# A change to a kernel

A Trainium2 kernel in raw Bass. Each change is traced through the code before it is run; then its result is given, and at the end why.

## The inputs

From the reference program:

~~~python
D_MODEL = 1024
BATCH = 1
SEQ = 1024
DEPTH = 1
ML_H = 4
ML_HD = D_MODEL // 8
ML_W = ML_H * ML_HD
ML_CONV = 4
ML_CHUNK = 64
ATT_H = 8
ATT_KV = 2
ATT_HD = 64
ATT_W = ATT_H * ATT_HD
WINDOW = 128
ATT_BLOCK = WINDOW
ROPE_THETA = 10000.0
MIX_W = ML_W + ATT_W
IN_COLS = 4 * ML_W + 2 * ML_H + ATT_W + 2 * ATT_KV * ATT_HD
D_FF = 2816
FFN_CONV = 3
N_MOD = 6
RMS_EPS = 1e-6
HEAD_DIM = 64
N_Q_HEADS = 8
N_KV_HEADS = 2
Q_PER_KV = N_Q_HEADS // N_KV_HEADS
ATTN_WIDTH = N_Q_HEADS * HEAD_DIM
KV_WIDTH = N_KV_HEADS * HEAD_DIM
ROPE_PAIRS = HEAD_DIM // 4
Q_BLOCK = 128
POOL_WINDOWS = (2, 4, 8, 16)
N_POOL_GROUPS = len(POOL_WINDOWS)
POOL_WIDTH = D_MODEL - ATTN_WIDTH
POOL_GROUP_DIM = POOL_WIDTH // N_POOL_GROUPS
MIX_WIDTH = ATTN_WIDTH + POOL_WIDTH
IN_WIDTH = ATTN_WIDTH + 2 * KV_WIDTH + POOL_WIDTH
D_FF_2 = ((8 * D_MODEL // 3 + 255) // 256) * 256
GRID_W = 64
EPS = 1e-6
_drawn_inputs = setup_inputs
def setup_inputs(seed=0):
    out = dict(first_inputs(seed))
    for name, value in second_inputs(seed + 1).items():
        if name != "x":
            out[name + "_2"] = value
    return out
def setup_inputs(seed=0):
    import zlib
    import numpy as np
    out = dict(_drawn_inputs(seed))
    spreads = {}
    factors = {'pre_mix_g': 3.751,
     'ml_conv_b': 8.0,
     'ml_i_b': 200.0,
     'ml_norm_g': 7.46,
     'attn_sinks': 8.0,
     'attn_norm_g': 4.042,
     'post_mix_g': 3.787,
     'pre_ffn_g': 2.773,
     'ffn_conv_b': 6.994,
     'post_ffn_g': 3.962,
     'norm1_g_2': 2.774,
     'q_norm_g_2': 8.0,
     'k_norm_g_2': 8.0,
     'pool_b_2': 6.442,
     'pool_scale_2': 3.127,
     'norm2_g_2': 7.709}
    for name, (base, spread) in spreads.items():
        noise = np.random.default_rng([zlib.crc32(name.encode()), seed]).standard_normal(out[name].shape)
        drawn = base * np.exp(spread * noise) if base else spread * noise
        out[name] = __import__('jax').numpy.asarray(drawn.astype(out[name].dtype))
    for name, factor in factors.items():
        out[name] = (out[name] * factor).astype(out[name].dtype)
    return out
~~~

## The kernel

This version passes the check below. Parts that the changes do not touch are left out, as marked.

~~~python
import math
from contextlib import ExitStack
import concourse.bass as bass
from concourse import mybir
F32 = mybir.dt.float32
F32R = mybir.dt.float32r
ALU = mybir.AluOpType
ACT = mybir.ActivationFunctionType
AX = mybir.AxisListType
P = 128
D = 1024
T = 1024
DK = D // P
NB = T // P
HALF = 512
FF = 2816
FT = FF // P
ML_H = 4
ML_W = ML_H * P
GATE_COL = 4 * ML_W
EPS = 1e-6
NEG = -1e30
SC = 0.125
RING = 4
RAW = 2
# ... lines 26 to 29 left out
T_FF = T_OUT + DK
T_IN2 = T_FF + 4
# ... lines 32 to 48 left out
    def __init__(self, off, i=None, per=0):
        self.off, self.i, self.per = off, i, per
# ... lines 51 to 54 left out
    def half(self, mul=1, add=0):
        return At(self.off // 2, self.i, self.per // 2).val(mul, add)
# ... lines 57 to 66 left out
class Chain:
    def __init__(self, eng, sem, start):
        self.eng, self.sem, self.n, self.box = eng, sem, start[0], start
    def step(self, ins):
        ins.then_inc(self.sem, 1)
        self.n += 1
        self.box[0] = self.n
    def wait(self, back=0):
        if self.n - back > 0:
            self.eng.wait_ge(self.sem, self.n - back)
    def link(self, ins):
        self.step(ins)
        self.wait()
def block_kernel(nc, a, out):
    ctx = ExitStack()
    with ctx:
        def sb(name, shape, dt=F32):
            return ctx.enter_context(nc.sbuf_tensor(name, shape, dt))
        sems, cleared = {}, []
        def sem(name):
            if name not in sems:
                sems[name] = cleared.pop() if cleared else ctx.enter_context(nc.semaphore(name))
            return sems[name]
# ... lines 90 to 97 left out
        par = sb("par", [P, 384])
        mod = sb("mod", [P, 48])
        coef = sb("coef", [P, 48])
# ... lines 101 to 107 stand in the diff
        with nc.sbuf_tensor("selF", [P, ML_H, P], F32) as select_rows, nc.sbuf_tensor("bandR", [P, 2, 2 * P], F32R) as bandR, \
             nc.sbuf_tensor("gateR", [P, 2, DK, 64], F32R) as gateR, nc.sbuf_tensor("gateF", [P, DK, 64], F32) as gateF:
            pass
        selF = select_rows[0:ML_H, :, :]
        shared = sb("shared", [P, 2560])
        raw = sb("raw", [P, RAW, D])
        with nc.sbuf_tensor("row_hi", [P, RING * D], F32) as row_hi:
            pass
        whi = sb("whi", [P, RING, D], F32R)
        with nc.sbuf_tensor("row_lo", [P, RING * D], F32) as row_lo:
            pass
        wlo = sb("wlo", [P, RING, D], F32R)
# ... lines 120 to 125 left out
        cbuf = sb("cbuf", [P, 4, T])
# ... lines 127 to 147 left out
        x_park = nc.dram_tensor("x_park", (P, DK, T), F32, kind="Internal").ap()
        spill = nc.dram_tensor("spill", (P, 6, T), F32, kind="Internal").ap()
        q_parts = nc.dram_tensor("query_parts", (P, NB, 4, 2, P), F32, kind="Internal").ap()
        loaded = [sem("weights_loaded0"), sem("weights_loaded1")]
        hi_done, lo_done = sem("weights_hi"), sem("weights_lo")
# ... lines 153 to 157 left out
        def load(sp, w, src):
            sp.wait_ge(hi_done, w.val(add=1))
            sp.wait_ge(lo_done, w.val(add=1))
            dst = raw[:, w.off % RAW, :]
# ... lines 162 to 175 stand in the diff
            if part == 0:
                act.wait_ge(gate, n)
            else:
                act.wait_ge(used, w.val(add=1))
            nc.scalar.activation(whi[:, w.off % RING, cols_], raw[:, w.off % RAW, cols_], ACT.Copy)\
              .then_inc(done if part == 0 else hi_done, 1)
        def split_lo_half(dve, w, part, ready, n, done):
            cols_ = slice(part * HALF, (part + 1) * HALF)
            if part == 0:
                dve.wait_ge(ready, n)
            else:
                dve.wait_ge(hi_done, w.val(add=1 + RAW))
            nc.vector.tensor_tensor(wlo[:, w.off % RING, cols_], raw[:, w.off % RAW, cols_],
                                    whi[:, w.off % RING, cols_].bitcast(F32), ALU.subtract)\
              .then_inc(done if part == 0 else lo_done, 1)
        def multiplied(eng, w):
            eng.wait_ge(used, w.val(add=1 + RING))
# ... lines 193 to 213 left out
        def product(pe, acc, w):
            s = w.off % RING
            pe.wait_ge(lo_done, w.val(add=1 + RAW))
# ... lines 217 to 225 left out
        def half(h):
            return slice(h * HALF, (h + 1) * HALF)
        def product_by_tiles(pe, acc, w, between, passed=None):
            s = w.off % RING
            pe.wait_ge(lo_done, w.val(add=1 + RAW))
# ... lines 231 to 289 left out
        par_in = ar(68, 3, P)
        band = gateF[:, :, :].rearrange("p a b -> p (a b)").rearrange("p (b k) -> p b k", b=2)
        csil, sinks, qg, kg = small[:, 0:8], small[:, 8:16], small[:, 16:17], small[:, 17:18]
        qg_scaled = coef[:, 36:37]
        gbias, eps, sinks_in, csig = small[:, 18:19], small[:, 19:20], small[:, 24:32], small[:, 32:40]
        s_par, s_small, s_c = sem("params_loaded"), sem("small_loaded"), sem("c_loaded")
# ... lines 296 to 321 left out
        class Norm:
# ... lines 323 to 338 left out
            def act_rstd(self, act, r):
                nc.scalar.activation(self.rstd[r], self.sums[r], ACT.Ln, bias=eps, scale=1.0 / D).then_inc(self.log_done, 1)
                act.wait_ge(self.log_done, r + 1)
                nc.scalar.activation(self.rstd[r], self.rstd[r], ACT.Exp, scale=-0.5).then_inc(self.rstd_done, 1)
            def act(self, act):
# ... lines 344 to 353 left out
                for k in range(DK):
                    act.wait_ge(self.scaled, last * DK + k + 1)
                    if self.shift is None:
                        ins = nc.scalar.activation(hhi[:, k, :], cbuf[:, k % 2, :], ACT.Copy)
                    else:
                        ins = nc.scalar.activation(hhi[:, k, :], cbuf[:, k % 2, :], ACT.Identity, bias=self.shift(k))
                    ins.then_inc(self.op_hi, 1)
                if self.park:
                    act.wait_ge(self.parked, 16)
            def pe(self, pe):
                if self.rounds == 2:
                    for k in range(DK):
                        pe.wait_ge(self.sq_done, k + 1)
                        sum_squares(self.sums[1], cbuf[:, k % 2, :], k == 0, k == DK - 1).then_inc(self.sum_done, 1)
            def pe_pair(self, pe, w, u0):
                pair_products(pe, w, self.op_lo, u0)
            def dve(self, dve):
                src, y, last = self.src, self.y, self.rounds - 1
# ... lines 372 to 385 left out
                for k in range(DK + 1):
# ... lines 387 to 392 left out
                    if k >= 1:
                        j = k - 1
                        dve.wait_ge(self.op_hi, j + 1)
                        if self.shift is None:
                            ins = nc.vector.tensor_tensor(hlo[:, j, :], cbuf[:, j % 2, :],
                                                          hhi[:, j, :].bitcast(F32), ALU.subtract)
                        else:
                            ins = nc.vector.scalar_tensor_tensor(
                                out=hlo[:, j, :], in0=cbuf[:, j % 2, :], scalar=self.shift(j),
                                in1=hhi[:, j, :].bitcast(F32), op0=ALU.add, op1=ALU.subtract)
                        ins.then_inc(self.op_lo, 1)
                if self.park:
                    dve.wait_ge(self.parked, 16)
        norm_mix = Norm("norm_mix", xt, lambda k: coef_col(0, k), lambda k: mod[:, k:k + 1], given=x_sums)
        with nc.Block("setup") as block:
# ... lines 408 to 414 stand in the diff
                def select(view, pattern, base, mult, fill=1.0, op=ALU.not_equal):
                    ch.link(nc.gpsimd.affine_select(out=view, in_=view, compare_op=op, fill=fill, base=base,
                                                    pattern=pattern, channel_multiplier=mult))
                select(identF[:, :], [[-1, P]], 0, 1)
                select(causal[:, :], [[1, P]], 0, -1, fill=NEG, op=ALU.is_ge)
# ... lines 420 to 429 stand in the diff
                ch.link(nc.gpsimd.memset(band[:, 0, 0:P], NEG))
                nc.gpsimd.memset(small[:, 20:21], 0.0).then_inc(consts, 1)
            @block.sync
            def _(sp):
# ... lines 434 to 441 left out
                    if n >= len(ada_slots):
                        sp.wait_ge(ada_added, n - len(ada_slots) + 1)
                    ada_load(n)
# ... lines 445 to 454 stand in the diff
                for g in range(2):
                    src = a["w_in"][0].rearrange("(k p) c -> p k c", p=P)[:, :, GATE_COL + 4 * g:GATE_COL + 4 * g + 4]
                    sp.dma_start(gateF[:, :, 32 * g:32 * g + 4], src).then_inc(gate_loaded, 16)
                for w in range(RAW, 4):
                    load(sp, At(w), tile_source(At(w)))
            @block.tensor
            def _(pe):
                pe.sem_inc(used, RING)
                pe.wait_ge(s_pool, 10)
                pe.wait_ge(s_c, 16)
                nc.tensor.transpose(c_turned, c_in, identF[0:DK, 0:DK]).then_inc(c_done, 1)
# ... lines 466 to 470 left out
                def turn(k):
                    if k >= 2:
                        pe.wait_ge(x_copied, k - 1)
                    for b in range(NB):
                        if k == 0 and b % 4 == 0:
                            pe.wait_ge(s_x[b // 4], 16)
                        mm = nc.tensor.transpose(down[k % 2][:, b * P:(b + 1) * P], xin[:, b, k * P:(k + 1) * P],
                                                 identF[:, :])
                    mm.then_inc(x_turned, 1)
# ... lines 480 to 498 left out
            def _(act):
# ... lines 500 to 505 left out
                for name, k in PAR_ROWS:
                    if not name.startswith("pad"):
                        src = srcs[name] if name in srcs else a[name].rearrange("a (j p) -> (a j) p", p=P)
                        act.dma_start(par_in[r % P:r % P + k, r // P, :], src).then_inc(s_par, 16)
                    r += k
                act.sem_inc(hi_done, RAW)
# ... lines 512 to 517 left out
                nc.scalar.activation(identR[:, :], identF[:, :], ACT.Copy).then_inc(consts, 1)
                nc.scalar.activation(bandR[:, :, :], band, ACT.Copy).then_inc(consts, 1)
# ... lines 520 to 529 left out
            def _(dve):
                dve.sem_inc(lo_done, RAW)
                dve.wait_ge(c_sig, 1)
                ch = Chain(dve, s_dve, dve_n)
# ... lines 534 to 536 left out
                for n in range(ADA_FIRST * DK):
# ... lines 538 to 545 left out
                    if n == 12:
                        dve.wait_ge(par_copied, 1)
                        dve.wait_ge(ada_reduced, 1)
                        ch.link(modulate(0, up[1][:, 0:DK]))
                for w in range(AHEAD):
                    split_lo(dve, At(w))
                dve.wait_ge(ada_reduced, 2)
                ch.link(modulate(1, up[1][:, HALF:HALF + DK]))
# ... lines 554 to 562 stand in the diff
                self.scaled_y, self.keep, self.back_parts = scaled_y, keep, back_parts
                self.shifted = sem(name + "_shifted") if keep is not None and shift is not None else None
                self.src, self.gain, self.shift, self.full = src, gain, shift, full
                self.y, self.y_gain, self.x_in, self.x_back = y, y_gain, x_in, x_back
                self.rounds = 2 if y is not None else 1
# ... lines 568 to 584 left out
            def count(self, r, k, h, first):
# ... lines 586 to 589 left out
                at = max(full, first)
# ... lines 591 to 599 left out
            def square(self, act, r, k, h, src):
# ... lines 601 to 605 left out
                nc.scalar.activation(cbuf[:, self.slot(r, k), tok], src[:, tok], ACT.Square).then_inc(self.squared[r], 1)
# ... lines 607 to 609 left out
            def add_squares(self, pool, r, h, ks):
                for k in ks:
# ... lines 612 to 616 left out
                    nc.gpsimd.tensor_tensor(total, total, cbuf[:, self.slot(r, k), tok], ALU.add).then_inc(self.added[r], 1)
            def pe_sums(self, pe, r, h):
                first = self.n_total(r)
                pe.wait_ge(self.added[r], self.n_added(r, first - 1, h))
# ... lines 621 to 652 left out
            def dve_operands(self, dve, h, ks):
                tok, n0 = half(h), h * DK
                for k in ks:
# ... lines 656 to 663 left out
                    if k >= 1:
                        j = k - 1
                        dve.wait_ge(self.op_hi, n0 + j + 1)
                        if self.shift is None or self.shifted:
                            ins = nc.vector.tensor_tensor(hlo[:, j, tok], self.operand(j, tok),
# ... lines 669 to 674 left out
            def act_operands(self, act, h, ks):
                tok = half(h)
                for k in ks:
# ... lines 678 to 682 left out
                    if self.shift is None or self.shifted:
                        ins = nc.scalar.activation(hhi[:, k, tok], self.operand(k, tok), ACT.Copy)
                    else:
                        ins = nc.scalar.activation(hhi[:, k, tok], self.operand(k, tok), ACT.Identity, bias=self.shift(k))
# ... lines 687 to 746 left out
        tables_in, raw_copied, rotated, rope_step = (sem("rope1_" + x) for x in ("tables", "copied", "rotated", "steps"))
        query_hi, query_lo = sem("query_hi"), sem("query_lo")
        hi_stored = [sem("query_hi_stored0"), sem("query_hi_stored1")]
        query_hi_of = [ar(16, T).bitcast(F32R), ar(20, T).bitcast(F32R)]
        def store_query(dma, j, lo, part, sem_):
            for b in range(2):
                dma.dma_start(q_parts[64 * lo:64 * lo + 64, :, j, b, :],
                              part[64 * b:64 * b + 64, :].rearrange("p (n t) -> p n t", t=P)).then_inc(sem_, 16)
# ... lines 755 to 773 left out
        def tok(c):
            return slice(c * P, (c + 1) * P)
        def exponents(dve, c):
            dve.wait_ge(rows_in[c // 2], 16)
            nc.vector.tensor_tensor(row_bc[:, :, tok(c)], row_bc[:, :, tok(c)],
                                    causal[:, :].unsqueeze(1).to_broadcast([P, ML_H, P]), ALU.add).then_inc(masked, 1)
        def exponentials(act, c):
            act.wait_ge(masked, c + 1)
# ... lines 782 to 787 stand in the diff
            sp.dma_start(sin_1, a["rope"][:, 1, :]).then_inc(tables_in, 16)
            for t in range(4, N_IN + 4):
                load(sp, At(t), tile_source(At(t)))
                for n in late_at(t - 2):
# ... lines 792 to 795 left out
                        sp.wait_ge(gains_stored, 16)
                        sp.wait_ge(g_pe, 1)
                    if n >= LATE:
# ... lines 799 to 804 stand in the diff
                    for c in range(0, NB, 2):
                        two = slice(c * P, (c + 2) * P)
                        sp.dma_start(row_bc[:, :, two], rows_dram[:, two].partition_broadcast(P))\
# ... lines 808 to 811 left out
        def in_pe(pe):
            norm_mix.pe_pair(pe, 0, 0)
            pe.wait_ge(gate_hi, 2)
            for hf in range(2):
                tok = slice(hf * HALF, (hf + 1) * HALF)
# ... lines 817 to 821 left out
            for t in range(2, N_IN):
                pe.wait_ge(up_free, t + 1)
                product(pe, up[t % 2], At(t))
                if t == 6:
                    pe.wait_ge(g_act, 5)
                    for i, row in enumerate((row_i, row_z, row_w, row_m)):
                        for c in range(NB):
                            at = (i * NB + c) * ML_H
# ... lines 830 to 840 left out
        def in_act(act):
            def rotate(r):
                if r:
                    act.wait_ge(rope_step, 3 * r)
                for quarter in (0, 32, 64, 96):
                    src, dst = slice(quarter, quarter + 32), slice(quarter ^ 32, (quarter ^ 32) + 32)
                    nc.scalar.activation(turned_sin[dst, :], cbuf[src, ROPED[r] % 4, :], ACT.Copy,
                                         scale=-1.0 if quarter & 32 else 1.0).then_inc(rotated, 1)
# ... lines 849 to 853 left out
            for t in range(N_IN):
                if t >= 2:
                    split_hi(act, At(t + AHEAD))
                if 4 <= t < 8:
# ... lines 858 to 862 left out
                    nc.scalar.activation(query_hi_of[n % 2], cbuf[:, (t - 2) % 4, :], ACT.Copy).then_inc(query_hi, 1)
# ... lines 864 to 872 left out
                c, acc, kind = cbuf[:, t % 4, :], up[t % 2][:, :], kind_of(t)
# ... lines 874 to 919 left out
            def link(ins):
                ins.then_inc(g_dve, 1)
                n[0] += 1
                dve.wait_ge(g_dve, n[0])
# ... lines 924 to 1168 left out
            def turn(c):
                if c:
                    pe.wait_ge(c_tokens, c)
                    pe.wait_ge(c_weights, c)
                for h in range(ML_H):
                    if c == 0:
                        pe.wait_ge(up_free, N_IN - 1 + h)
                    nc.tensor.transpose(ps_k[:, h, :], qk[:, 4 + h, tok(c)], identF[:, :])
                    nc.tensor.transpose(ps_v[:, h, :], vt[:, h, tok(c)], identF[:, :])
                    mm = nc.tensor.matmul(ps_s[:, h, :], qk[:, 4 + h, tok(c)], qk[:, h, tok(c)], start=True, stop=True)
                mm.then_inc(c_turned, 1)
# ... lines 1180 to 1305 left out
        cos_t, sin_t = ar(40, T), ar(44, T)
        gflat = gateR[:, :, :, :].rearrange("p i a b -> p (i a b)")
        hflat, lflat = hhi[:, :, :].rearrange("p k t -> p (k t)"), hlo[:, :, :].rearrange("p k t -> p (k t)")
        def attention(name, full, stage, ka, va, mix=None, following=None):
# ... lines 1310 to 1373 left out
                def pe(self, pe):
                    for c in range(NB):
                        mm = nc.tensor.transpose(down[0][:, c * P:(c + 1) * P], va[:, c * P:(c + 1) * P], identF[:, :])
                    mm.then_inc(S["vturned"], 1)
# ... lines 1378 to 1430 left out
            with nc.Block(name) as block:
# ... lines 1432 to 1556 left out
                def _(pe):
# ... lines 1558 to 1586 left out
                    def turn(n, e):
                        u, sl = unit(n, e), e % 2
                        pe.wait_ge(S["scaled"], u.val(add=1))
                        for h in range(2):
                            ge(pe, S["p_lo"], At(2 * u.off + h, u.i, 2 * u.per), -1)
                            for k in range(4):
                                src = prob[sl][:, (4 * h + k) * P:(4 * h + k + 1) * P] if full else \
                                    prob[sl][:, k * wk + h * P:k * wk + (h + 1) * P]
                                mm = nc.tensor.transpose(ps_t[:, (4 * h + k) * P:(4 * h + k + 1) * P], src,
                                                         identF[:, :])
                            mm.then_inc(S["turned"], 1)
# ... lines 1598 to 1632 left out
                    def body(n, more):
                        for e in range(per_n):
# ... lines 1635 to 1649 left out
                            if group_under(n, e) is not None:
                                if full:
                                    part = e % units
# ... lines 1653 to 1664 left out
                def _(dve):
# ... lines 1666 to 1700 left out
                    def outputs(n, gr, g):
                        dve.wait_ge(S["out_copy"], gr.val(add=1))
                        for half in range(2):
                            o_ = ps_o[side(gr)][0:64, :].rearrange("p (j s t) -> p j s t", s=2, t=P)[:, :, half, :]
                            t_ = otmp[0:64, :].rearrange("p (j s t) -> p j s t", s=2, t=P)[:, :, half, :]
                            ins = nc.vector.tensor_tensor(qa[64 * half:64 * half + 64, 2 * g:2 * g + 2, tokens(n)],
                                                          o_, t_, ALU.add)
                        ins.then_inc(S["out"], 1)
# ... lines 1709 to 1722 left out
                    def body(n, more):
                        for e in range(per_n):
# ... lines 1725 to 1737 left out
                            if gr is not None and full:
# ... lines 1739 to 1741 left out
                            outputs(n, group(n, per_n - 1), 1)
                    query_blocks(dve, ahead, body)
                    if full:
# ... lines 1745 to 1751 stand in the diff
                self.keys = keys
            def sp(self, sp, first_query):
                in_sp(sp)
                chunk_sp(sp, first_query)
            def act(self, act):
                in_act(act)
                chunk_act(act, self.keys)
                self.keys.act_values(act)
# ... lines 1760 to 1766 left out
            def pe(self, pe):
                in_pe(pe)
                self.last_turn = chunk_pe(pe, self.keys)
                pe.wait_ge(c_scaled, NB)
# ... lines 1771 to 1778 left out
        class Mix:
# ... lines 1780 to 1844 left out
            def act(self, act):
                def hi(h, j):
# ... lines 1847 to 1894 left out
            def pe(self, pe):
                norm, base = self.norm, self.base
                self.lead.pe_pair(pe, base, self.u0)
                for t in (2, 3):
                    pe.wait_ge(up_free, self.u0 + t + 1)
                    product(pe, up[t % 2], At(base + t))
                for i in range(4):
                    if i < 2:
                        pe.wait_ge(up_free, self.u0 + 4 + i + 1)
                    pe.wait_ge(lo_done, base + 4 + i + 1 + RAW)
                    product_half(quad[i], base + 4 + i, 0).then_inc(self.first_half, 1)
                product_half(quad[0], base + 4, 1, range(0, 4))
                norm.pe_sums(pe, 0, 0)
                product_half(quad[0], base + 4, 1, range(4, DK)).then_inc(used, 1)
                for i in (1, 2):
                    product_half(quad[i], base + 4 + i, 1).then_inc(used, 1)
                product_half(quad[3], base + 7, 1, range(0, 5))
                if norm.rounds == 2:
                    norm.pe_sums(pe, 1, 0)
                product_half(quad[3], base + 7, 1, range(5, DK)).then_inc(used, 1)
# ... lines 1915 to 1990 left out
        class SplitFeedForward:
# ... lines 1992 to 1994 left out
            T_AT = {1: (0, 0), 3: (0, 1), 2: (4, 1), 4: (4, 0)}
            T_OF = {1: 2, 2: 3, 4: 1, 5: 4}
            T_SPLITS = [(i, k) for k in range(4) for i in (1, 3, 2)] + [(4, k) for k in range(4)]
            DOWN = (("11", None, None, 0), ("12", None, None, 1), ("22", None, None, 6), ("sum", None, None, 4),
# ... lines 1999 to 2001 left out
            X_PARTS = ((0, 1), (4, 1), (4, 0), (0, 0))
# ... lines 2003 to 2258 left out
            def pe(self, pe):
                F = self.F
                self.lead.pe(pe)
                self.norm.pe_quad(pe, self.base)
                for j in range(2, self.PAIRS):
                    self.pe_pair(pe, j)
                self.pe_units(pe)
# ... lines 2266 to 2371 left out
                nc.vector.tensor_tensor(self.wl(e), self.weight(j, e), self.wh(e).bitcast(F32), ALU.subtract).then_inc(F["wlo"], 1)
# ... lines 2373 to 2381 left out
                nc.vector.tensor_tensor(self.hid[p], acc, g, ALU.mult).then_inc(self.F["first"], 1)
# ... lines 2383 to 2406 left out
                nc.vector.tensor_tensor(self.wl(e), self.sums[s], self.wh(e).bitcast(F32), ALU.subtract).then_inc(F["lo"], 1)
# ... lines 2408 to 2825 left out
                nc.vector.tensor_tensor(self.hid[p], v, g, ALU.mult).then_inc(self.F["first"], 1)
# ... lines 2827 to 3011 left out
        class Pooling:
# ... lines 3013 to 3019 left out
            def link(self, pool, ins):
                ins.then_inc(self.step, 1)
                self.steps += 1
                pool.wait_ge(self.step, self.steps)
# ... lines 3024 to 3028 left out
            def sums(self, pool, g, n):
                one, two = padded[4], padded[g]
                pool.wait_ge(self.given, n)
# ... lines 3032 to 3052 left out
            def last_mean(self, pool):
                u, s = pool_u[:, 0, :], cbuf[:, 3, :]
                pool.wait_ge(self.given, 4)
# ... lines 3056 to 3077 left out
            def act(self, act, g):
                act.wait_ge(self.product_done, self.order(g))
                nc.scalar.activation(pool_u[:, g, :], self.bank(g)[:, :], ACT.Identity, bias=coef[:, 32 + g:33 + g],
                                     scale=par_col("pool_scale_2", g)).then_inc(self.biased, 1)
        pooling = Pooling()
        ROPED2 = (0, 5, 6, 7, 8)
        POOLED2 = (2, 3, 4, 9)
        q_stored = [sem(f"query_stored{j}") for j in range(4)]
        tables, squared, summed, logs, roots, normed, turned, stepped, q_hi, q_lo, passed = (
            sem("rope2_" + x) for x in ("tables", "squares", "sums", "logs", "rstd", "normed", "rotated", "steps",
                                        "hi", "lo", "passed"))
# ... lines 3089 to 3094 stand in the diff
            def row_of(self, t):
                return kvq[:, t + 4 if t < 2 else t - 5, :]
            def hi_part(self, j):
                return cbuf[:, 1 if j < 3 else 3, :]
# ... lines 3099 to 3134 stand in the diff
                for t in range(4, N_IN2):
                    pe.wait_ge(up_free, in2_base + t + 1)
                    w, acc = At(t + T_IN2), up[t % 2]
                    if t < 6:
# ... lines 3139 to 3149 stand in the diff
                pe.wait_ge(up_free, in2_base + 8 + 3)
            def pe_second(self, pe):
                pe.wait_ge(up_free, in2_base + 9 + 3)
            def pe_third(self, pe):
                pe.wait_ge(stepped, 15)
                pooling.product(pe, 1)
            def pe_unit(self, pe, e):
# ... lines 3157 to 3159 left out
                    pooling.product(pe, 3)
            def root(self, act, n):
                act.wait_ge(summed, n + 1)
# ... lines 3163 to 3173 stand in the diff
                act.wait_ge(norm1_2.parked, 32)
                for t in range(N_IN2):
                    if t >= 2:
# ... lines 3177 to 3182 stand in the diff
                        act.wait_ge(passed, 2)
                        self.keys.act_keys(act, 0)
                    if t >= 6:
# ... lines 3186 to 3191 stand in the diff
                    if t in POOLED2:
                        g = (t - 1) % 8 % 4
                        if g:
                            nc.scalar.activation(padded[g][:, 8:8 + T], acc, ACT.Copy)
                        else:
                            act.wait_ge(passed, 6)
                            self.keys.act_values(act)
                            multiplied(act, At(t + T_IN2))
                        nc.scalar.activation(pool_u[:, g, :], acc, ACT.Copy).then_inc(up_free, 1)
                        act.wait_ge(up_free, in2_base + t + 3)
                        act.sem_inc(pooling.given, 1)
                    else:
                        nc.scalar.activation(self.row_of(t), acc, ACT.Copy).then_inc(up_free, 1)
                    if t in ROPED2:
                        n = ROPED2.index(t)
                        act.wait_ge(up_free, in2_base + t + 3)
                        nc.scalar.activation(cbuf[:, 2 + n % 2, :], self.row_of(t), ACT.Square).then_inc(squared, 1)
                self.query_hi(act, 3)
            def act_unit(self, act, e):
# ... lines 3211 to 3221 stand in the diff
                nc.vector.scalar_tensor_tensor(out=row, in0=row, scalar=kg if n == 0 else qg_scaled, in1=head_root,
# ... lines 3223 to 3230 stand in the diff
                dve.wait_ge(stepped, 3 * n + 2)
                nc.vector.tensor_tensor(row, row, turned_sin2, ALU.add).then_inc(stepped, 1)
            def query_lo(self, dve, j):
                row = self.row_of(5 + j)
                dve.wait_ge(q_hi, j + 1)
                nc.vector.tensor_tensor(row.bitcast(F32R), row, self.hi_part(j), ALU.subtract).then_inc(q_lo, 1)
            def dve(self, dve):
                ffn1.dve(dve)
# ... lines 3239 to 3244 stand in the diff
                        self.rope(dve, 0)
                    if t >= 7:
                        self.query_lo(dve, t - 7)
                    if t >= 6:
                        self.head_norm(dve, t - 5)
                    if 6 <= t < 9:
                        self.rope(dve, t - 5)
                dve.wait_ge(passed, 4)
                self.keys.dve_keys(dve, 0)
                self.keys.dve_keys(dve, 1)
                self.rope(dve, 4)
            def dve_second(self, dve):
                self.keys.dve_values(dve)
# ... lines 3258 to 3260 left out
            def pool(self, pool):
# ... lines 3262 to 3270 left out
                pool.wait_ge(pooling.mean, 3)
                pool.wait_ge(passed, 4)
                for s in retired_later:
# ... lines 3274 to 3280 stand in the diff
                self.op_hi, self.op_lo, self.lows = sem("mix2_hi"), sem("mix2_lo"), DK
                self.order = (6, 7, 0, 1, 5, 2, 3, 4)
            def tile(self, j):
                return qa[:, j, :] if j < 4 else pool_u[:, j - 4, :]
            def hi(self, act, j):
# ... lines 3286 to 3300 left out
            def pe_pair(self, pe, w, u0):
                pe.wait_ge(sem("attn2_exp"), 8 * NB)
                for t in range(2):
                    pe.wait_ge(up_free, u0 + t + 1)
                    pe.wait_ge(lo_done, w + t + 1 + RAW)
# ... lines 3306 to 3439 left out
            def turn(self, o, k, b):
                return nc.tensor.transpose(o, xt[:, k, b * P:(b + 1) * P], identF[:, :])
            def pe(self, pe, i):
                b = self.EARLY[i]
                if i >= 2:
                    pe.wait_ge(self.copied, i - 1)
                for k in range(DK):
                    mm = self.turn(up[b % 2][:, k * P:(k + 1) * P], k, b)
                mm.then_inc(self.turned, 1)
# ... lines 3449 to 3497 left out
_INS = ["x", "c", "w_ada", "b_ada", "pre_mix_g", "w_in", "ml_conv_w", "ml_conv_b", "ml_i_b", "ml_f_b", "ml_norm_g",
# ... lines 3499 to 3509 left out
    row = ((t // 64).astype(f)[None, :] * inv[:, None]).astype(f)
    col = ((t % 64).astype(f)[None, :] * inv[:, None]).astype(f)
    two = _np.tile(_np.concatenate([row, row, col, col]), (2, 1))
    rope = _np.stack([_np.cos(one), _np.sin(one), _np.cos(two), _np.sin(two)], axis=1).astype(f)
# ... lines 3514 to 3524 left out
    rope, edge = position_tables()
    given = {**{n: _np.ascontiguousarray(inputs[n]) for n in _INS}, "rope": rope, "edge": edge}
# ... lines 3527 to 3533 left out
~~~

## The check

Each version is built for the chip and then run in the instruction-level simulator with its race detector on. The run must end, and the outputs must be finite and agree with the reference within bounds. A version can fail by a data race, a semaphore race, a deadlock, NaN or inf, wrong values, a read of memory that it has not written, or a refusal by the build. The simulator fills memory that was never written with NaN and refuses most reads of bytes that still belong to an earlier tile.

## Change 1, to the kernel above

~~~diff
--- before.py
+++ after.py
@@ -101,7 +101,7 @@
         identF = sb("identF", [P, P])
         onesF = sb("onesF", [P, P])
         pairF = sb("pairF", [P, P])
-        rotB = sb("rotB", [P, P])
+        pairQ = sb("pairQ", [P, P])
         causal = sb("causal", [P, P])
         small = sb("small", [P, 64])
         identR = sb("identR", [P, P], F32R)
@@ -162,14 +162,42 @@
             if len(src.shape) == 3:
                 dst = dst.rearrange("p (k c) -> p k c", k=DK)
             sp.dma_start(dst, src).then_inc(loaded[w.off % RAW], 16)
+        HEADS2 = {0: "key", 5: "query", 6: "query", 7: "query", 8: "query"}
+        def head_kind(w):
+            return HEADS2.get(w.off - T_IN2) if w.i is None else None
+        def loaded_order(v, b):
+            return v.rearrange("p (n b j) -> p n b j", b=2, j=16)[:, :, b, :]
+        def head_order(v, kind, b):
+            if kind == "key":
+                return v.rearrange("p (n b a j) -> p n b a j", b=2, a=2, j=16)[:, :, b, :, :]\
+                        .rearrange("p n a j -> p n (a j)")
+            return v.rearrange("p (k b m) -> p k b m", b=2, m=64)[:, :, b, :]
+        def head_parts(hi, lo, src, kind, b):
+            n = dict(a=2) if kind == "key" else dict(a=4)
+            view = "p (n a) j -> p n a j"
+            given = loaded_order(src, b).rearrange(view, **n)
+            return [head_order(v, kind, b).rearrange("p n (a j) -> p n a j", j=16) for v in (hi, lo)] + [given]
         def split_hi(act, w):
             act.wait_ge(loaded[w.off % RAW], w.half(16, 16))
             act.wait_ge(used, w.val(add=1))
-            nc.scalar.activation(whi[:, w.off % RING, :], raw[:, w.off % RAW, :], ACT.Copy).then_inc(hi_done, 1)
+            hi, lo, src = whi[:, w.off % RING, :], wlo[:, w.off % RING, :], raw[:, w.off % RAW, :]
+            if head_kind(w):
+                for b in range(2):
+                    hi_b, _, src_b = head_parts(hi, lo, src, head_kind(w), b)
+                    ins = nc.scalar.activation(hi_b, src_b, ACT.Copy)
+                ins.then_inc(hi_done, 1)
+            else:
+                nc.scalar.activation(hi, src, ACT.Copy).then_inc(hi_done, 1)
         def split_lo(dve, w):
             dve.wait_ge(hi_done, w.val(add=1 + RAW))
-            nc.vector.tensor_tensor(wlo[:, w.off % RING, :], raw[:, w.off % RAW, :],
-                                    whi[:, w.off % RING, :].bitcast(F32), ALU.subtract).then_inc(lo_done, 1)
+            hi, lo, src = whi[:, w.off % RING, :], wlo[:, w.off % RING, :], raw[:, w.off % RAW, :]
+            if head_kind(w):
+                for b in range(2):
+                    hi_b, lo_b, src_b = head_parts(hi, lo, src, head_kind(w), b)
+                    ins = nc.vector.tensor_tensor(lo_b, src_b, hi_b.bitcast(F32), ALU.subtract)
+                ins.then_inc(lo_done, 1)
+            else:
+                nc.vector.tensor_tensor(lo, src, hi.bitcast(F32), ALU.subtract).then_inc(lo_done, 1)
         def split_hi_half(act, w, part, gate, n, done):
             cols_ = slice(part * HALF, (part + 1) * HALF)
             act.wait_ge(loaded[w.off % RAW], w.half(16, 16))
@@ -408,7 +436,7 @@
             @block.gpsimd
             def _(pool):
                 ch = Chain(pool, s_pool, pool_n)
-                for m in (par_in, identF, onesF, pairF, rotB, causal, selF, band):
+                for m in (par_in, identF, onesF, pairF, pairQ, causal, selF, band):
                     ch.step(nc.gpsimd.memset(m[tuple([slice(None)] * len(m.shape))], 1.0 if m is onesF else 0.0))
                 ch.step(nc.gpsimd.memset(eps, EPS))
                 ch.wait()
@@ -420,10 +448,9 @@
                 select(selF[:, :, :], [[-1, ML_H], [0, P]], 0, 1)
                 for b in range(2):
                     ch.link(nc.gpsimd.memset(pairF[64 * b:64 * b + 64, 64 * b:64 * b + 64], 1.0))
-                for m, h in ((rotB, 16),):
-                    v = m[:, :].rearrange("k (g s j) -> k g s j", s=2, j=h)
-                    select(v[:, :, 0, :], [[-2 * h, P // (2 * h)], [-1, h]], -h, 1, fill=-1.0)
-                    select(v[:, :, 1, :], [[-2 * h, P // (2 * h)], [-1, h]], 0, 1)
+                for b in range(4):
+                    rows_ = pairQ[32 * b:32 * b + 32, :].rearrange("p (s h x) -> p s h x", s=2, h=2)
+                    ch.link(nc.gpsimd.memset(rows_[:, :, b % 2, :], 1.0))
                 for b in range(2):
                     select(band[:, b, :], [[-1, 2 * P]], P, 1, fill=NEG, op=ALU.is_ge)
                     select(band[:, b, :], [[1, 2 * P]], -1, -1, fill=NEG, op=ALU.is_ge)
@@ -445,10 +472,6 @@
                 for w in range(RAW):
                     load(sp, At(w), tile_source(At(w)))
                 sp.dma_start(sinks_in, a["attn_sinks"].partition_broadcast(P)[:, 0, :]).then_inc(s_small, 16)
-                for b in range(2):
-                    for col, name in ((16, "q_norm_g_2"), (17, "k_norm_g_2")):
-                        sp.dma_start(small[64 * b:64 * b + 64, col:col + 1], a[name].rearrange("a p -> p a"))\
-                          .then_inc(s_small, 16)
                 sp.dma_start(small[0:4, 18:19], a["ml_i_b"].rearrange("a p -> p a")).then_inc(s_small, 16)
                 sp.dma_start(small[32:36, 18:19], a["ml_f_b"].rearrange("a p -> p a")).then_inc(s_small, 16)
                 sp.wait_ge(gate_zero, 1)
@@ -554,9 +577,8 @@
                 ch.step(gains(0, "pre_mix_g", 1))
                 ch.step(nc.vector.tensor_tensor(coef[:, 32:36], par_col("pool_b_2", 0, 4), par_col("pool_scale_2", 0, 4),
                                                 ALU.mult))
-                dve.wait_ge(s_small, 16 * 7)
+                dve.wait_ge(s_small, 16 * 3)
                 nc.vector.tensor_scalar(sinks, sinks_in, -1.0, None, ALU.mult).then_inc(sinks_scaled, 1)
-                nc.vector.tensor_scalar(qg_scaled, qg, SC, None, ALU.mult)
         class HalfNorm:
             def __init__(self, name, src, gain, shift, full, y=None, y_gain=None, x_in=None, x_back=None,
                          scaled_y=None, keep=None, back_parts=1):
@@ -782,6 +804,20 @@
             for h in range(ML_H):
                 ins = nc.scalar.activation(row_bc[:, h, tok(c)], row_bc[:, h, tok(c)], ACT.Exp, bias=cols[:, 0, c, h:h + 1])
             ins.then_inc(decayed, 1)
+        heads_staged = sem("rope2_staged")
+        tables_2 = nc.dram_tensor("rope2_tables", (P, 2, T), F32, kind="Internal").ap()
+        head_gains = nc.dram_tensor("head_gains", (2, P), F32, kind="Internal").ap()
+        def stage_heads(sp):
+            for block_ in range(4):
+                for ax in range(2):
+                    rows_ = slice(32 * block_ + 16 * ax, 32 * block_ + 16 * ax + 16)
+                    sp.dma_start(tables_2[rows_, :, :], a["rope"][32 * ax:32 * ax + 16, 2:4, :]).then_inc(heads_staged, 16)
+            for h in range(2):
+                src = [a[n][0].rearrange("(a b j) -> b a j", a=2, b=2) for n in ("q_norm_g_2", "k_norm_g_2")]
+                dst = (head_gains[0].rearrange("(b h a j) -> h b a j", b=2, h=2, a=2)[h],
+                       head_gains[1].rearrange("(h b a j) -> h b a j", b=2, h=2, a=2)[h])
+                for d, s in zip(dst, src):
+                    sp.dma_start(d, s).then_inc(heads_staged, 16)
         def in_sp(sp):
             norm_mix.sp(sp)
             sp.dma_start(cos_1, a["rope"][:, 0, :]).then_inc(tables_in, 16)
@@ -799,6 +835,8 @@
                         sp.wait_ge(late_added, n - LATE + 1)
                     sp.dma_start(late_row[n % LATE], ada_rows(ADA_FIRST + n // DK, n % DK))\
                       .then_inc(late_loaded[n % LATE], 16)
+                if t == 8:
+                    stage_heads(sp)
                 if t == N_IN - 1:
                     sp.wait_ge(rows_stored, 16)
                     sp.wait_ge(late_reduced, 6 - ADA_FIRST)
@@ -1745,7 +1783,7 @@
                         following.dve(dve)
         lasting = ("weights_loaded0", "weights_loaded1", "weights_hi", "weights_lo", "tiles_multiplied", "up_free",
                    "dve_step", "spilled0", "spilled1", "spilled2", "spilled3", "gate_rows_stored", "gain_rows_stored",
-                   "query_hi_stored0", "query_hi_stored1")
+                   "query_hi_stored0", "query_hi_stored1", "rope2_staged")
         used_up = [n for n in sems if n not in lasting]
         class FirstLead:
             def __init__(self, keys):
@@ -3089,6 +3127,7 @@
         in2_base = n_up[0]
         n_up[0] += N_IN2
         head_root, turned_sin2 = down[0][:, :], down[1][:, :]
+        gain_ready = sem("rope2_query_weights")
         class SecondInput:
             def __init__(self, keys):
                 self.keys = keys
@@ -3099,36 +3138,38 @@
             def sp(self, sp):
                 ffn1.sp(sp)
                 pooling.sp(sp)
-                sp.dma_start(cos_t, a["rope"][:, 2, :]).then_inc(tables, 16)
-                sp.dma_start(sin_t, a["rope"][:, 3, :]).then_inc(tables, 16)
+                sp.wait_ge(heads_staged, 16 * 12)
+                sp.dma_start(cos_t, tables_2[:, 0, :]).then_inc(tables, 16)
+                sp.dma_start(sin_t, tables_2[:, 1, :]).then_inc(tables, 16)
+                for i in range(2):
+                    sp.dma_start(small[:, 16 + i:17 + i], head_gains[i:i + 1, :].rearrange("a p -> p a")).then_inc(tables, 16)
                 for t in range(4, N_IN2 + 4):
                     load(sp, At(t + T_IN2), tile_source(At(t + T_IN2)))
                     if t >= 11:
                         self.store(sp, t - 11)
             def store(self, sp, j):
                 sp.wait_ge(q_hi, j + 1)
-                store_query(sp, j, 0, self.hi_part(j), q_stored[j])
+                self.store_part(sp, j, 0, self.hi_part(j))
                 sp.wait_ge(q_lo, j + 1)
-                store_query(sp, j, 1, self.row_of(5 + j), q_stored[j])
+                self.store_part(sp, j, 1, self.row_of(5 + j))
+            def store_part(self, sp, j, lo, part):
+                for b in range(2):
+                    for h in range(2):
+                        at, src = 64 * lo + 32 * b, 64 * b + 32 * h
+                        sp.dma_start(q_parts[at:at + 32, :, j, h, :],
+                                     part[src:src + 32, :].rearrange("p (n t) -> p n t", t=P)).then_inc(q_stored[j], 16)
             def sp_query(self, sp, j):
                 if j == 3:
                     self.store(sp, j)
-                sp.wait_ge(q_stored[j], 64)
+                sp.wait_ge(q_stored[j], 128)
             def head_sums(self, pe, n):
                 pe.wait_ge(squared, n + 1)
                 if n:
                     pe.wait_ge(normed, n)
                 for h in range(2):
-                    mm = nc.tensor.matmul(head_root[:, half(h)], pairF[:, :], cbuf[:, 2 + n % 2, half(h)], start=True, stop=True)
+                    mm = nc.tensor.matmul(head_root[:, half(h)], (pairQ if n else pairF)[:, :], cbuf[:, 2 + n % 2, half(h)],
+                                          start=True, stop=True)
                 mm.then_inc(summed, 1)
-            def rotate(self, pe, n):
-                pe.wait_ge(normed, n + 1)
-                if n:
-                    pe.wait_ge(stepped, 3 * n)
-                for h in range(2):
-                    mm = nc.tensor.matmul(turned_sin2[:, half(h)], rotB[:, :], self.row_of(ROPED2[n])[:, half(h)], start=True,
-                                          stop=True)
-                mm.then_inc(turned, 1)
             def pe(self, pe):
                 ffn1.pe(pe)
                 norm1_2.pe_quad(pe, T_IN2)
@@ -3139,11 +3180,9 @@
                         product(pe, acc, w)
                         if t == 4:
                             self.head_sums(pe, 0)
-                        else:
-                            self.rotate(pe, 0)
                     else:
                         n = t - 5
-                        between = {2: lambda n=n: self.head_sums(pe, n), 6: lambda n=n: self.rotate(pe, n)}
+                        between = {2: lambda n=n: self.head_sums(pe, n)}
                         if t == 9:
                             between[7] = lambda: self.keys.pe(pe)
                         product_by_tiles(pe, acc, w, between, passed if t == 9 else None)
@@ -3163,11 +3202,22 @@
                 nc.scalar.activation(head_root, head_root, ACT.Ln, bias=eps, scale=1.0 / 64).then_inc(logs, 1)
                 act.wait_ge(logs, n + 1)
                 nc.scalar.activation(head_root, head_root, ACT.Exp, scale=-0.5).then_inc(roots, 1)
+            def rotate(self, act, n):
+                row = self.row_of(ROPED2[n])
+                act.wait_ge(normed, n + 1)
+                if n:
+                    act.wait_ge(stepped, 3 * n)
+                w = 64 if n else 32
+                for at in range(0, P, 2 * w):
+                    first, second = slice(at, at + w), slice(at + w, at + 2 * w)
+                    nc.scalar.activation(turned_sin2[first, :], row[second, :], ACT.Copy, scale=-1.0)
+                    ins = nc.scalar.activation(turned_sin2[second, :], row[first, :], ACT.Copy)
+                ins.then_inc(turned, 1)
             def query_hi(self, act, j):
                 act.wait_ge(stepped, 3 * j + 6)
                 if 0 < j < 3:
                     act.wait_ge(q_lo, j)
-                    act.wait_ge(q_stored[j - 1], 64)
+                    act.wait_ge(q_stored[j - 1], 128)
                 nc.scalar.activation(self.hi_part(j).bitcast(F32R), self.row_of(5 + j), ACT.Copy).then_inc(q_hi, 1)
             def act(self, act):
                 ffn1.act(act)
@@ -3177,6 +3227,7 @@
                         split_hi(act, At(t + T_IN2 + AHEAD))
                     if t == 5:
                         self.root(act, 0)
+                        self.rotate(act, 0)
                     if t >= 7:
                         self.query_hi(act, t - 7)
                     if t == 9:
@@ -3186,6 +3237,8 @@
                         self.root(act, t - 5)
                     if t == 9:
                         self.keys.act_keys(act, 1)
+                    if t >= 6:
+                        self.rotate(act, t - 5)
                     if t < N_IN2 - 1:
                         multiplied(act, At(t + T_IN2))
                     acc = (quad[t] if t < 4 else up[t % 2])[:, :]
@@ -3211,11 +3264,11 @@
                 if e == 0:
                     pooling.act(act, 1)
                     act.wait_ge(q_lo, 3)
-                    act.wait_ge(q_stored[2], 64)
+                    act.wait_ge(q_stored[2], 128)
                 if e in (2, 3):
                     pooling.act(act, e)
                 if e == 4:
-                    act.wait_ge(q_stored[3], 64)
+                    act.wait_ge(q_stored[3], 128)
             def head_norm(self, dve, n):
                 row = self.row_of(ROPED2[n])
                 dve.wait_ge(roots, n + 1)
@@ -3223,8 +3276,6 @@
                                                op0=ALU.mult, op1=ALU.mult).then_inc(normed, 1)
             def rope(self, dve, n):
                 row = self.row_of(ROPED2[n])
-                if n == 0:
-                    dve.wait_ge(tables, 32)
                 dve.wait_ge(turned, n + 1)
                 nc.vector.tensor_tensor(turned_sin2, turned_sin2, sin_t, ALU.mult).then_inc(stepped, 1)
                 nc.vector.tensor_tensor(row, row, cos_t, ALU.mult).then_inc(stepped, 1)
@@ -3239,6 +3290,10 @@
                 for t in range(N_IN2):
                     if t >= 2:
                         split_lo(dve, At(t + T_IN2 + AHEAD))
+                    if t == 4:
+                        dve.wait_ge(tables, 64)
+                        nc.vector.tensor_scalar(qg_scaled, qg, SC, None, ALU.mult).then_inc(gain_ready, 1)
+                        dve.wait_ge(gain_ready, 1)
                     if t == 5:
                         self.head_norm(dve, 0)
                     if t == 6:
@@ -3274,7 +3329,7 @@
                     pool.sem_clear(s)
                 self.keys.pool_zeros(pool)
             def pool_last(self, pool):
-                pool.wait_ge(q_stored[3], 64)
+                pool.wait_ge(q_stored[3], 128)
                 pooling.last_mean(pool)
         class Operands:
             def __init__(self):
~~~

### Trace

1. Hunks in order.
- `rotB` becomes `pairQ`, same [P,P].
- `split_hi`/`split_lo` permute the columns of ring tiles T_IN2+0 (key) and +5..+8 (query) in `whi`/`wlo`.
- The setup memset list and the `pairQ` fill change.
- Four gain loads leave setup; the `s_small` wait goes 7 to 3; `qg_scaled` moves.
- `stage_heads`: DRAM `tables_2`, `head_gains`, semaphore `heads_staged`, called at t == 8 and added to `lasting`.
- New semaphore `gain_ready`.
- Second-input SP: tables and gains through `tables` (64); stores in four pieces; `q_stored` 64 to 128.
- PE: `rotate` removed at t == 5 and from slot 6 of `between`; `head_sums` picks `pairQ` or `pairF`.
- ACT: new `rotate`, writing PSUM `down[1]`.
- DVE: `rope(0)` loses its tables wait, which moves to t == 4.

2. Column permutation. Key: `given` is 1024 = 32·2·16; choosing b gives [P,32,16], then [P,16,2,16]. `head_order` "(n b a j)" has n = 16 and gives [P,16,32], then [P,16,2,16]. Query: "(k b m)" has k = 8 and gives [P,8,64], then [P,8,4,16], against `given` with a = 4, [P,8,4,16]. Shapes match, with three free dims. A key row is 64h+32b+16a+j; a query row is 64b+32h+16a+j. Each pair of instructions increments on the second only, on one in-order queue, so the counts stay one per tile.

3. Does every key or query tile go through `split_hi` and not `split_hi_half`? Tiles T_IN2+4 onward go through `split_hi` if AHEAD is 2. The splits of T_IN2+0..3 lie in omitted lines, so whether the key tile 0 is permuted stays open.

4. `pairQ`: rows 32b..32b+31 get ones in columns "(s h x)", x = 32, at h = b % 2. Row h equals column h for both halves, so the sum covers one query head's 64 dims. Starts 0, 32, 64, 96 with 32 rows are aligned. For n = 0 the key keeps each head in one block of 64, so `pairF` is right.

5. Rotation sign. The old first select put −1 at row 32g+16+j, column 32g+j: first = −second; then second = +first. The new code writes `turned_sin2[first]` from `row[second]` with scale −1.0, and the other plain. w = 32 for the key, 64 for queries, which are the b distances. ACT may write 4-byte PSUM elements, and the existing `turned_sin` copy already moves 32-partition blocks across partitions. Agrees.

6. Tables and gains. `position_tables` stacks row,row,col,col in sixteens; `tables_2` takes rows 32·ax..+16 into 32·block+16·ax, that is, row by a. Query gain "(b h a j)" and key "(h b a j)" match the row orders. 8 + 4 = 12 DMAs, and SP waits `16 * 12`. Four loads into `tables` give 64, closed by `dve.wait_ge(tables, 64)` ahead of `qg_scaled`, and `gain_ready` orders its read in `head_norm`. SP issues these before its load loop, so DVE stopping at t == 4 closes no cycle.

7. `s_small`: sinks, `ml_i_b` and `ml_f_b` remain, 3·16, and the printed wait says that. Any other waiter is in omitted lines.

8. Query stores: lo, b, h send part rows 64b+32h to `q_parts[64lo+32b.., :, j, h]`. Head h's dims are ordered (b a j), as in the key. Two parts of four DMAs is 8·16 = 128, and each printed waiter has 128.

9. Deadlock check of the new ACT rotate. t = 5: `root(0)`, then rotate(0) waits normed 1; DVE t = 5 `head_norm(0)` needs roots 1 only. t = 6: rotate(1) waits normed 2 and stepped 3; DVE t = 6 runs rope(0) (turned 1 is there), head_norm(1), rope(1). t = 9: rotate(4) waits normed 5 and stepped 12; rope(3) ran at DVE t = 8. No cycle.

10. Is `down[1]` free for ACT's first write? If `quad` takes in `down[1]`, ACT itself drained it at t < 4, and tiles 2 and 3 are followed by `act.wait_ge(up_free, in2_base + t + 3)`. Later writes wait stepped 3n, after rope's final add reads it. `pe_third` waits stepped 15. Ordered.

11. The waits that went with the removed PE rotate. The old t == 9 dictionary held 2: head_sums(4), 6: rotate(4), 7: keys.pe. rotate(4) began with `pe.wait_ge(normed, n + 1)`, that is normed 5. The new one holds only 2 and 7.
Who uses what after slot 2? `head_sums(4)` waits squared 5 and normed 4, and writes `head_root = down[0]`. ACT `root(4)` then runs Ln and Exp in place on `head_root`, and DVE `head_norm(4)` reads it as in1, incrementing normed to 5.
Slot 7 runs `self.keys.pe(pe)`, whose printed body starts at once with `nc.tensor.transpose(down[0][:, c * P:(c + 1) * P], va[...], identF[:, :])` for c = 0..7. That is the same 128 × 1024 PSUM region, and no wait precedes it.

12. Does anything else hold slot 7 back? Between slots 2 and 7 PE issues tile matmuls into `up[1]` with operands that are already split, and it increments `passed` itself. The middle of `product_by_tiles` is omitted, but its arguments (acc, w, between, passed) name neither `normed` nor `roots`. `normed` 4 covers only the previous query. ACT at t == 9 must do `act_keys(0)`, Ln and Exp before DVE can start `head_norm(4)`, and nothing tells PE that this is done. `act_values` waits on `passed` 6, an ACT wait that orders ACT after PE and not the reverse.

13. Consequence: PE's write of `down[0]` is unordered against ACT's in-place Ln/Exp and DVE's read of it. In the Trainium skill (PSUM — Partial Sum Buffer), PE writing a bank × quadrant while ACT or DVE touches it is a collision that hardware does not arbitrate, and engines are ordered only through semaphores (Trainium Architecture). Earlier rounds are safe: head_sums(n) has normed n for n = 1..4. Only this last reuse of `down[0]` lost its guard.

14. Weighing. The arithmetic of the permutation is consistent where printed, and the counts agree. Open items are the split of key tile 0 and hidden `s_small` waiters. The definite fault is the lost normed 5 wait ahead of `keys.pe` at t == 9. Finite timing might let PE's five tiles outlast ACT and DVE, but the race detector needs only the missing order. The forecast is a data race on `down[0]`.

Verdict before the run: it fails with a data race (chance of passing: 10 in 100).

### Result

The version failed with a data race.

~~~text
PsumBankConflict: PSUM bank conflict (core 0): PE WRITE(ps2) and the earlier Activation WRITE(ps2) both use PSUM bank 4, partitions 0-31, and nothing orders them: the earlier instruction is Activation instruction #1082 and engine PE is only synchronized with Activation instructions through #1077.
Prior Instruction I-8795 : ACT Activation wait:S[ada_loaded2]>=5 out=[dt.float32@ps2_set:[[1024, 128], [1, 1024]]] in=[dt.float32@ps2_set:[[1024, 128], [1, 1024]], dt.float32@small_set+19:[[64, 128], [1, 1]], 0.015625, 0] func=ActivationFunctionType.Ln  update:S[ada_loaded1]++1
Current Instruction I-14626 :  PE Matmult out=[dt.float32@ps2_set:[[1024, 128], [1, 128]]] in=[dt.float32@identF_set:[[128, 128], [1, 128]], dt.float32@arena_set+9216:[[18176, 128], [1, 128]]] start_tensor_calc=True stop_tensor_calc=True is_transpose=True tile_size=(128, 128) tile_position=(0, 0) 
~~~

## Trying a fix

Steps 11 to 13 found this fault. The PE transpose I-14626 into `ps2`, bank 4, belongs to `keys.pe`; Activation instruction #1082 is the `Ln` of `root`, scale 0.015625, past the #1077 that PE knows. A repair can restore `normed` 5 before slot 7, since it follows both ACT and DVE.

~~~diff
--- before.py
+++ after.py
@@ -3185,5 +3185,5 @@
                         between = {2: lambda n=n: self.head_sums(pe, n)}
                         if t == 9:
-                            between[7] = lambda: self.keys.pe(pe)
+                            between[7] = lambda: (pe.wait_ge(normed, 5), self.keys.pe(pe))
                         product_by_tiles(pe, acc, w, between, passed if t == 9 else None)
                 pe.wait_ge(up_free, in2_base + 8 + 3)
~~~

The fifth `normed` increment follows `root(4)` and the last DVE read of `down[0]`, so the transposes start after both. The wait needs `head_sums(4)`, which PE issues in slot 2, and `passed` 2; the old slot 6 wait for the same count closed no cycle. What remains is risk in left-out lines: the split of key tile 0, other `s_small` waiters, or another order that the removed PE rotations supplied. A pass is likelier than not. Chance of passing: 76 in 100.

The patched version passed the check.

The run confirms that `normed` 5 in slot 7 closes the race and that the check finds no further fault behind it; the patched version was not run on a chip. It cures the fault and gives up no part of the change. PE can again stop for DVE's `head_norm(4)`, now in slot 7 where the first kernel stopped in slot 6. No other printed place needs the same mend.

## Why change 1 failed

The deciding rule is from the Trainium skill's PSUM page: two engines on one bank and quadrant need a semaphore order, whatever the addresses. Before the change, the `normed` wait that opened PE's own `rotate(4)` in slot 6 also protected slot 7, because PE's queue is in order.

On a chip the result would be at risk whenever PE arrives early: for accesses that overlap in time the page gives `PSUM_COLLISION`, wrong reads and dropped writes.

The trace in hindsight. Steps 11 to 13 decided it. The DVE read that step 13 added is unguarded in the same way but is not in the message; the one restored wait covers it too.

Step 12's "it increments `passed` itself" rests on the left-out body of `product_by_tiles`. Steps 3 and 7 left key tile 0's split and other `s_small` waiters open. The patched version keeps both unchanged and passed, so the check raised nothing on either. The same holds for the permutation, the counts of 64 and 128, and ACT's `rotate` in steps 2 to 10. The trace named no second fault.

To carry over. When work moves from one engine to another, list every wait the deleted instruction made on its old engine, and check whether a later instruction on that queue relied on it before touching PSUM, SBUF or other memory that another engine or a DMA uses.
